# A change to a kernel

A Trainium2 kernel in Tile. Each change is traced through the code before it is run; then its result is given, and at the end why.

## The inputs

From the reference program:

~~~python
D_MODEL = 1024
BATCH = 1
SEQ = 2048
DEPTH = 2
DEC_BATCH = 1
DEC_SEQ = 64
PAST_LEN = 256
CHUNK = 64
HEAD_DIM = 64
N_HEADS_A = 16
N_KV_A = 2
WINDOW_A = 128
PAST_CHUNKS_A = WINDOW_A // CHUNK
N_HEADS_B = 16
PAST_CHUNKS_B = 8
REL_CLIP_B = 128
T5_BUCKETS = 32
T5_MAX_DIST = 128
WIDTH_A = N_HEADS_A * HEAD_DIM
WIDTH_B = N_HEADS_B * HEAD_DIM
IN_A = 2 * WIDTH_A + 2 * N_KV_A * HEAD_DIM
IN_B = 2 * WIDTH_B + 2 * N_HEADS_B * HEAD_DIM
EPS = 1e-6
NEG_INF = -1e30
kernel_name = 'hybrid_streaming_swa_sink_chunkband_step'
_drawn_inputs = setup_inputs
def setup_inputs(seed: int = 0) -> dict:
    key = jax.random.key(seed)
    ks = jax.random.split(key, 20)
    f32 = jnp.float32
    la = min(WINDOW_A, PAST_LEN)
    lb = min(PAST_CHUNKS_B * CHUNK, PAST_LEN)
    nrm = lambda k, shape, s=1.0: (jax.random.normal(k, shape, f32) * s).astype(f32)
    return {
        'x_prompt': nrm(ks[0], (BATCH, SEQ, D_MODEL)),
        'x_sample': nrm(ks[1], (DEC_BATCH, DEC_SEQ, D_MODEL)),
        'cache_k_a': nrm(ks[2], (DEC_BATCH, la, N_KV_A, HEAD_DIM)),
        'cache_v_a': nrm(ks[3], (DEC_BATCH, la, N_KV_A, HEAD_DIM)),
        'cache_k_b': nrm(ks[4], (DEC_BATCH, lb, N_HEADS_B, HEAD_DIM)),
        'cache_v_b': nrm(ks[5], (DEC_BATCH, lb, N_HEADS_B, HEAD_DIM)),
        't5_table': nrm(ks[6], (T5_BUCKETS, N_HEADS_A), 0.3),
        'norm_a': 1.0 + nrm(ks[7], (D_MODEL,), 0.02),
        'w_in_a': nrm(ks[8], (D_MODEL, IN_A), D_MODEL ** -0.5),
        'q_norm_a': 1.0 + nrm(ks[9], (HEAD_DIM,), 0.02),
        'k_norm_a': 1.0 + nrm(ks[10], (HEAD_DIM,), 0.02),
        'sinks_a': nrm(ks[11], (N_HEADS_A,), 0.5),
        'w_out_a': nrm(ks[12], (WIDTH_A, D_MODEL), WIDTH_A ** -0.5),
        'norm_b': 1.0 + nrm(ks[13], (D_MODEL,), 0.02),
        'w_in_b': nrm(ks[14], (D_MODEL, IN_B), D_MODEL ** -0.5),
        'q_norm_b': 1.0 + nrm(ks[15], (HEAD_DIM,), 0.02),
        'k_norm_b': 1.0 + nrm(ks[16], (HEAD_DIM,), 0.02),
        'rel_bias_b': nrm(ks[17], (N_HEADS_B, 2 * REL_CLIP_B + 1), 0.3),
        'w_out_b': nrm(ks[18], (WIDTH_B, D_MODEL), WIDTH_B ** -0.5),
    }
def setup_inputs(seed=0):
    import zlib
    import numpy as np
    out = dict(_drawn_inputs(seed))
    spreads = {}
    factors = {'t5_table': 2.804,
     'norm_a': 2.834,
     'q_norm_a': 8.0,
     'sinks_a': 64.0,
     'norm_b': 2.726,
     'q_norm_b': 8.0,
     'rel_bias_b': 4.377}
    for name, (base, spread) in spreads.items():
        noise = np.random.default_rng([zlib.crc32(name.encode()), seed]).standard_normal(out[name].shape)
        drawn = base * np.exp(spread * noise) if base else spread * noise
        out[name] = __import__('jax').numpy.asarray(drawn.astype(out[name].dtype))
    for name, factor in factors.items():
        out[name] = (out[name] * factor).astype(out[name].dtype)
    return out
~~~

## The kernel

This version passes the check below. Parts that the changes do not touch are left out, as marked.

~~~python
import math
from contextlib import ExitStack
import concourse.bass as bass
import concourse.tile as tile
from concourse import mybir
from concourse.masks import make_identity
from concourse._compat import with_exitstack
F32 = mybir.dt.float32
F32R = mybir.dt.float32r
AF = mybir.ActivationFunctionType
ALU = mybir.AluOpType
AX = mybir.AxisListType
P = 128
D = 1024
KC = 8
SEQ = 2048
TS = 64
TOK = SEQ + TS
UT = 256
NU = SEQ // UT
NT = SEQ // P
NO = 8
OT = TOK // NO
HD = 64
CA = 128
CB = 256
EPS = 1e-6
BIG = 1e30
VL = 383
WB = 3
XB = 3
# ... lines 32 to 65 left out
):
    nc = tc.nc
    cp = ctx.enter_context(tc.tile_pool(name="cp", bufs=1))
    sb = ctx.enter_context(tc.tile_pool(name="sb", bufs=2))
# ... lines 70 to 72 left out
    def const(shape, name, dt=F32):
        return cp.tile(shape, dt, tag=name, name=name)
    def t(tag, shape, bufs=2, dt=F32):
        uid[0] += 1
        return sb.tile(shape, dt, tag=tag, name=f"{tag}_{uid[0]}", bufs=bufs)
    def psum(tag, cols, bufs, pool=None):
# ... lines 79 to 82 left out
    load = nc.sync.dma_start
    store = nc.sync.dma_start
# ... lines 85 to 88 left out
    mhalf = const([P, 4], "mhalf")
    nc.vector.memset(mhalf, -0.5)
    gain = const([P, 2, KC], "gain")
# ... lines 92 to 94 left out
    qsc = const([P, 2], "qsc")
# ... lines 96 to 98 left out
    kgr = const([P, 2, 2 * HD], "kgr")
# ... lines 100 to 106 left out
    def bias_vectors_a():
        oh = t("res", [P, 2 * OT], 2)
# ... lines 109 to 125 left out
    def bias_tile(layer, head, corner):
        b = t("bias", [P, 256], 6)
        src = vec[layer, head, 0, 127:128]
        load(b, bass.AP(tensor=src.tensor, offset=src.offset, ap=[[VL - 1, P], [1, 256]]))
# ... lines 130 to 133 left out
    def copy_caches():
        store(ka_s[0:64, :], ck_a_rows[0][64:128, :])
        store(va_s[0:64, :], ck_a_rows[1][64:128, :])
        store(kb_s[0:192, :], ck_b_rows[0][64:256, :])
        store(vb_s[0:192, :], ck_b_rows[1][64:256, :])
    units = [(u, UT, [(2 * u, 0, P), (2 * u + 1, P, P)]) for u in range(NU)]
# ... lines 140 to 199 stand in the diff
            nc.tensor.matmul(ps[:, 2 * i : 2 * i + 2], part[:, i * P : (i + 1) * P], ones, start=True, stop=True)
        v = t("ms", [P, 4])
        w = len(tiles)
        nc.vector.tensor_scalar(
            v[:, : 2 * w], ps[:, : 2 * w], 1.0 / D, EPS, op0=ALU.mult, op1=ALU.add
        )
        tt = tiles[0][0]
        nc.gpsimd.tensor_tensor(
            rr[layer][:, tt : tt + w],
            v[:, : 2 * w].rearrange("p (i e) -> p i e", e=2)[:, :, 0],
            mhalf[:, :w],
            op=ALU.pow,
        )
    def project(tile_, xc, w, C, res):
# ... lines 214 to 221 stand in the diff
                nc.tensor.matmul(ps[:n, :C], xh[:, k % 2, :n], wl, start=False, stop=False)
                if k > 0:
                    nc.tensor.matmul(ps[:, :C], xh[:, k % 2, :], wh, start=False, stop=k == KC - 1)
                cost = 2 * C / 2400
            else:
                xh, xl = (a[:, k % 2, t0 : t0 + n] for a in (xh, xl))
                nc.tensor.matmul(ps[:n, :C], xh, wh, start=k == 0, stop=False)
                nc.tensor.matmul(ps[:n, :C], xh, wl, start=False, stop=False)
                nc.tensor.matmul(ps[:n, :C], xl, wh, start=False, stop=k == KC - 1)
                cost = 3 * C / 2400
            if k < KC - 1:
# ... lines 233 to 235 left out
    def scaled(layer, tt, n, dst, ps):
# ... lines 237 to 239 left out
        else:
            nc.scalar.activation(dst[:n], ps[n:], AF.Identity, scale=sc[n:])
            nc.vector.scalar_tensor_tensor(dst[:n], ps[:n], sc[:n], dst[:n], op0=ALU.mult, op1=ALU.add)
    def evacuate(layer, tt, n, ps, C, G, b=None):
        a = t("pa", [P, 384], 4)
        scaled(layer, tt, n, a[:, : C - G], ps[:, : C - G])
        if not G:
            return a
        if b is not None:
            scaled(layer, tt, n, b[:, :G], ps[:, C - G : C])
            return a
        b = t("pb", [P, 256], 5)
        scaled(layer, tt, n, b[:, :G], ps[:, C - G : C])
# ... lines 253 to 284 stand in the diff
    KSA = const([P, CB + TS], "KSA", F32R)
    KSB = const([P, CB + TS], "KSB", F32R)
# ... lines 287 to 299 stand in the diff
        if both:
            split_to(KSA[0:64, 0:C], KSA[64:128, 0:C], raw[0:64, :C])
            split_to(KSB[64:128, 0:C], KSB[0:64, 0:C], raw[64:128, :C])
        else:
            r2 = t("bias", [P, 256], 6)
            load(r2[0:64, :C], ktsrc[64:128, :])
            split_to(KSA[0:64, 0:C], KSA[64:128, 0:C], raw[0:64, :C])
            split_to(KSB[0:64, 0:C], KSB[64:128, 0:C], r2[0:64, :C])
        rv = t("bias", [P, 256], 6)
        rvv = rv[:, : C].rearrange("p (c h d) -> p c h d", h=2, d=HD)
        load(rvv, vsrc)
        nt = C // P
        for c in range(nt):
            split_to(VS[:, c, :, 0:HD], VS[:, c, :, HD:P], rvv[:, c])
    def transpose(out, in_):
# ... lines 315 to 325 stand in the diff
            self.jobs.append(j)
        def step(self):
            if self.gen is None:
                self.n += 1
# ... lines 330 to 340 stand in the diff
            c = next(self.gen, None)
            if c is None:
# ... lines 343 to 348 stand in the diff
                pass
    filler = Filler()
    finished = {}
    def layer_a():
        items = []
        st = Item()
        st.w, st.x, st.bias = {}, {}, {}
        def add_unit(qd, unit):
            u, T, tiles = unit
# ... lines 358 to 375 stand in the diff
                    if qd == 0:
# ... lines 377 to 397 stand in the diff
                    if qd == 1 and u == 0 and t0 == 0:
                        bias_vectors_b()
                        copy_caches()
                    yield c
            for it in mine:
                filler.total += 8 * (2 if it.tile[2] < P else 3) * (512 if qd else 768) / 2400
                it.mark = filler.total
            filler.add(prefetch, weights if u == 0 else None, gen)
        for qd in range(4):
            for unit in units[:-2] + [units[-1], units[-2]]:
                add_unit(qd, unit)
        def keys(it, tp):
            tt, t0, n = it.tile
            gk = ksc[:, 0:1]
            if it.unit[0] == NU:
                kd = [a[:, CA : CA + TS] for a in (KSA, KSB)]
            else:
                kd = [a[:, tt * P : (tt + 1) * P] for a in (KA, KB)]
            for kk, rows in zip(kd, halves):
                nc.scalar.activation(kk[0:64], tp[rows], AF.Identity, scale=gk[rows])
            for kk, rows in zip(kd, halves):
                nc.vector.scalar_tensor_tensor(
                    kk[64:128], tp[rows], gk[rows], kk[0:64].bitcast(F32),
# ... lines 421 to 426 stand in the diff
                transpose(tp[:, 2 * n : 3 * n], it.kv[:n, 0:128])
            for j in range(2):
                transpose(tp[:, j * n : (j + 1) * n], it.pr[:n, j * P : (j + 1) * P])
            if it.qd == 0:
                keys(it, tp[:, 2 * n : 3 * n])
            it.q1 = q1 = t("q1", [P, 4, P], 2, F32R)
            it.q2 = q2 = t("q2", [64, 4, P], 2, F32R)
            d1 = [q1.rearrange("p (j e) s -> p j e s", e=2)[:, :, hh, :n] for hh in range(2)]
            d2 = [q2.rearrange("p (j e) s -> p j e s", e=2)[:, :, hh, :n] for hh in range(2)]
# ... lines 436 to 448 stand in the diff
            if qd not in st.bias:
                st.bias[qd] = [bias_tile(0, 4 * qd + h, True) for h in range(4)]
                if qd == 0:
                    load_cache(ckt_a, cv_a, CA, False)
            bias = st.bias[qd]
            kv = qd // 2
            K = (KA, KB)[kv]
            if u == NU:
                K = (KSA, KSB)[kv]
                k0, nk, b0 = 0, CA + TS, 0
                it.vts = [(VS[:, 0, kv], P), (VS[:TS, 1, kv], TS)]
            elif tt == 0:
                k0, nk, b0 = 0, P, P
                it.vts = [(VT[:, 0, kv], P)]
            else:
                k0, nk, b0 = (tt - 1) * P, 2 * P, 0
# ... lines 465 to 467 left out
            for h in range(4):
# ... lines 469 to 471 left out
                nc.tensor.matmul(Sv[h][:n, :nk], it.q1[:, h, :n], keys_, start=True, stop=False)
                nc.tensor.matmul(Sv[h][:n, :nk], it.q2[:, h, :n], keys_[0:64], start=False, stop=True)
            it.nm = nm = t("nm", [P, 4], 3)
            it.sm = sm = t("sm", [P, 4], 3)
            it.pe = []
            for j in range(2):
                p = t("p", [P, 640], 4)
# ... lines 479 to 494 stand in the diff
            nc.gpsimd.tensor_tensor(sm[:n], sm[:n], es[:n], op=ALU.add)
            nc.vector.reciprocal(sm[:n], sm[:n])
            it.G = G = t("G", [P, 256])
            nc.gpsimd.tensor_tensor(
                G[:n].rearrange("p (h d) -> p h d", d=HD),
                it.gate[:n].rearrange("p (h d) -> p h d", d=HD),
                sm[:n].unsqueeze(2).to_broadcast([n, 4, HD]),
                op=ALU.mult,
            )
        def values(it):
            qd = it.qd
# ... lines 506 to 508 left out
            hi, lo = [], []
            for c, (vt, kn) in enumerate(it.vts):
                PT = psum_a("sa", 512, 4)
                for h in range(4):
# ... lines 513 to 519 stand in the diff
                transpose(GT[:, j * n : (j + 1) * n], it.G[:n, j * P : (j + 1) * P])
            it.gt = gate_t(GT[:, : 2 * n].rearrange("p (j s) -> p j s", j=2), n)
        def outputs(it):
            qd = it.qd
            tt, t0, n = it.tile
            hi, lo = it.hi, it.lo
            O = psum("o", 512, 1)
            m = len(it.vts)
            for c, (vt, kn) in enumerate(it.vts):
                nc.tensor.matmul(O[:, : 4 * n], vt, hi[c], start=c == 0, stop=False)
                nc.tensor.matmul(O[:, : 4 * n], vt, lo[c], start=False, stop=c == m - 1)
            finish_pairs(
# ... lines 532 to 534 left out
                og[0][:, 2 * qd : 2 * qd + 2, tt * P : tt * P + n],
            )
            key = 0, it.unit[0]
            finished[key] = finished.get(key, 0) + 1
        def pipeline():
            N = len(items)
            for i in range(-3, N + 1):
                c0 = filler.done
# ... lines 543 to 553 stand in the diff
                filler.to(c0 + 0.95 * (end - c0))
                if 0 <= i - 1:
                    outputs(items[i - 1])
                filler.to(end)
                assert i + 3 >= N or items[i + 3].ready
        return pipeline
    def gate_t(GT, n):
        J = GT.shape[1]
        gt = t("gt", [P, 256], 1)
        gtv = gt[:, : J * n].rearrange("p (j s) -> p j s", j=J)
        nc.scalar.activation(gtv, GT, AF.Identity, scale=0.5)
        return gtv
    def finish_pairs(Ov, gtv, n, dst):
        J = gtv.shape[1]
        o1 = t("o1", [P, 256])
        o1v = o1[:, : J * n].rearrange("p (j s) -> p j s", j=J)
        for hh, rows in enumerate(halves):
            nc.scalar.copy(o1v[rows], Ov[64:128, :, hh, :])
        for hh, rows in enumerate(halves):
# ... lines 573 to 575 left out
    def layer_b():
        its = []
        st = Item()
        st.w, st.x, st.bias = {}, {}, {}
        def add_unit(hp, unit):
            u, T, tiles = unit
            it = Item()
            it.hp, it.unit, it.ready = hp, unit, False
            its.append(it)
            last = u == NU
            cols = slice(2 * hp * HD, (2 * hp + 2) * HD)
# ... lines 587 to 616 stand in the diff
            it.mark = filler.total
            filler.add(prefetch, weights if u == 0 else None, gen)
        for hp in range(8):
# ... lines 620 to 625 stand in the diff
                load_cache(ckt_b[it.hp], cv_b[it.hp], CB, True)
            tp = psum("tp", 512, 1)
            for pr, (tt, t0, n) in zip(it.prs, tiles):
                for j in range(2):
                    transpose(tp[:, j * T + t0 : j * T + t0 + n], pr[:n, j * P : (j + 1) * P])
            it.q1 = q1 = t("q1", [P, 2, UT], 2, F32R)
            it.q2 = q2 = t("q2", [P, UT], 2, F32R)
            if u == NU:
                kd = [a[:, CB : CB + TS] for a in (KSA, KSB)]
            else:
                kd = [a[:, u * UT : (u + 1) * UT] for a in (KA, KB)]
            qt = [tp[r, 0:T] for r in halves]
            kt = [tp[r, T : 2 * T] for r in halves]
# ... lines 639 to 654 stand in the diff
            if hp not in st.bias:
                st.bias[hp] = [bias_tile(1, 2 * hp + e, False) for e in range(2)]
            bias = st.bias[hp][h]
# ... lines 658 to 663 stand in the diff
                it.base = 0 if last else max(tt - 4, 0)
            if last:
                K, k0, nk = (KSA, KSB)[h], 0, CB + TS
                near, b0 = P, 0
            else:
                kt0 = max(tt - 4, 0)
                K, k0, nk = (KA, KB)[h], kt0 * P, (tt - kt0 + 1) * P
                near, b0 = max(nk - 256, 0), 256 - min(nk, 256)
            S = psum_b("sb", 1024, 2)
            rows = halves[h]
            o = 512 - near
            for c0, c1 in ((0, near), (near, nk)):
                if c0 == c1:
                    continue
                kk = K[:, k0 + c0 : k0 + c1]
                dst = S[:n, o + c0 : o + c1]
                nc.tensor.matmul(dst, it.q1[:, h, t0 : t0 + n], kk, start=True, stop=False)
                nc.tensor.matmul(dst, it.q2[rows, t0 : t0 + n], kk[rows], start=False, stop=True)
            nmh = it.nm[:n, 2 * i + h : 2 * i + h + 1]
            if near:
                if nk == 5 * P:
# ... lines 685 to 700 stand in the diff
                it.G = G = t("G", [P, 256])
                for e in range(len(tiles)):
                    nc.gpsimd.tensor_tensor(
                        G[:n, e * P : (e + 1) * P].rearrange("p (h d) -> p h d", d=HD),
                        it.gate[:n, e].rearrange("p (h d) -> p h d", d=HD),
                        it.sm[:n, 2 * e : 2 * e + 2].unsqueeze(2).to_broadcast([n, 2, HD]),
                        op=ALU.mult,
                    )
        def values(it, i, h):
            u, T, tiles = it.unit
# ... lines 711 to 715 left out
            if last:
                sizes, kb = [P, P, TS], 0
# ... lines 718 to 720 left out
            PT = psum_b("sb", 1024, 2)
            PTv = PT.rearrange("p (c x) -> p c x", x=P)
            for c, kn in enumerate(sizes):
                transpose(PTv[:kn, c, :n], it.p[i, h][:n, c * P : c * P + kn])
            full = sum(kn == P for kn in sizes)
            groups = [(0, full, P)]
# ... lines 727 to 737 stand in the diff
            last = u == NU
            n = tiles[0][2]
            sizes = it.sizes
            if h == 0:
                it.O = psum("o", 512, 1)
            else:
                GT = psum("tp", 512, 1)
                for e, (_, t0, _) in enumerate(tiles):
                    transpose(GT[:, t0 : t0 + n], it.G[:n, e * P : (e + 1) * P])
                gt = gate_t(GT[:, :T].rearrange("p (j s) -> p j s", j=1), T)
# ... lines 748 to 758 left out
            for x, (vt, c, kn, q0, q1_) in enumerate(mm):
                dst = it.O[:, h * T + q0 : h * T + q1_]
                nc.tensor.matmul(dst, vt, it.ph[h][:kn, c, q0:q1_], start=x == 0, stop=False)
                nc.tensor.matmul(dst, vt, it.pl[h][:kn, c, q0:q1_], start=False, stop=x == len(mm) - 1)
            if h == 1:
                finish_pairs(
                    it.O[:, : 2 * T].rearrange("p (j e s) -> p j e s", j=1, e=2),
                    gt,
                    T,
                    og[1][:, it.hp : it.hp + 1, u * UT : u * UT + T],
# ... lines 769 to 776 stand in the diff
                c0 = filler.done
                end, near = c0 + PACE_B * len(heads), 1e9
                if x + 2 < len(its):
                    near = its[x + 2].mark
                    end = max(near, min(end, its[x + 3].mark - 1.0 if x + 3 < len(its) else end))
                def goal(s):
# ... lines 783 to 792 stand in the diff
                    if pend is not None:
                        outputs(*pend)
                    pend = nxt
                    goal(2 * y + 2)
# ... lines 797 to 799 left out
                assert x + 2 >= len(its) or its[x + 2].ready
            values(*prev)
            filler.to(filler.done + 2.6)
            if pend is not None:
                outputs(*pend)
            filler.to(filler.done + 2.6)
            outputs(prev[0], prev[2])
        return pipeline
    def output_jobs(layer, half, xin, xout):
# ... lines 809 to 822 stand in the diff
                for m in range(4):
                    if m % 2 == 0:
                        c = 4 * half + m
                        res = t("res", [P, 2 * OT], 2)
                        rv = res.rearrange("p (k s) -> p k s", k=2)
# ... lines 828 to 835 stand in the diff
                        if k < KC - 1:
                            yield 3 * OT / 2400
                    nc.vector.tensor_tensor(rv[:, m % 2], ps[:, :OT], rv[:, m % 2], op=ALU.add)
                    if m % 2:
                        store(xout[:, c : c + 2, o : o + OT], rv)
                    if m == 3:
                        key = ("x1", "y")[layer], j
                        finished[key] = finished.get(key, 0) + 1
                    yield 3 * OT / 2400
            filler.total += 96 * OT / 2400
# ... lines 846 to 848 left out
    with tc.manual_schedule(engines={mybir.EngineType.PE}):
        attend_a = layer_a()
        for half in range(2):
            output_jobs(0, half, x0, x1)
        attend_b = layer_b()
        for half in range(2):
            output_jobs(1, half, x1, y)
        with tc.tile_pool(name="pa", bufs=4, space=bass.MemoryType.PSUM) as scores_pool[0]:
# ... lines 857 to 862 stand in the diff
    (P, 2 * HD),
    (P, 2 * HD),
    (512, D),
    (512, D),
    (P, 2 * HD),
    (P, 2 * HD),
# ... lines 869 to 871 left out
def _t5_onehot():
# ... lines 873 to 878 left out
    oh = np.zeros((32, VL), np.float32)
    oh[b, np.arange(VL)] = 1.0
    return oh
def kernel(**inputs):
# ... lines 883 to 894 left out
    ins = {}
# ... lines 896 to 945 left out
    for name, arr in ins.items():
        arr = np.ascontiguousarray(arr)
        arrays[f"in_{name}_dram"] = arr
        args.append(
            nc.dram_tensor(f"in_{name}_dram", arr.shape, _mybir.dt.from_np(arr.dtype), kind="ExternalInput").ap()
        )
    for i, shape in enumerate(_OUTS):
        args.append(nc.dram_tensor(f"out_{i}_dram", shape, _mybir.dt.float32, kind="ExternalOutput").ap())
# ... lines 954 to 961 left out
~~~

## The check

Each version is built for the chip and then run in the instruction-level simulator with its race detector on. The run must end, and the outputs must be finite and agree with the reference within bounds. A version can fail by a data race, a semaphore race, a deadlock, NaN or inf, wrong values, a read of memory that it has not written, or a refusal by the build. The simulator fills memory that was never written with NaN and refuses most reads of bytes that still belong to an earlier tile. Tile gives a tile its slot at its first write; tiles of one tag take their slots in the order in which the code first writes them, while other ready work may be reordered; a deadlock over slots is found when the kernel is built.

## Change 1, to the kernel above

~~~diff
--- before.py
+++ after.py
@@ -140,60 +140,147 @@
     units.append((NU, TS, [(NT, 0, TS)]))
     og = [dr.tile([P, KC, TOK], F32, tag=n, name=n) for n in ("oga", "ogb")]
     x1 = dr.tile([P, KC, TOK], F32, tag="x1", name="x1")
-    def load_weights(src, C, g):
-        res = []
-        J = 512 // C
-        for c in range(KC // J):
-            raw = t("wraw", [P, 512], WB)
-            rv = raw.rearrange("p (k c) -> p k c", k=J)
-            load(rv, src[c // 2, :, J * (c % 2) : J * (c % 2 + 1), :])
-            wh = t("wh", [P, J, C], 12, F32R)
-            wl = t("wl", [P, J, C], 12, F32R)
-            if g is None:
-                nc.scalar.copy(wh, rv)
-                nc.vector.tensor_tensor(wl, rv, wh.bitcast(F32), op=ALU.subtract)
-            else:
-                for j in range(J):
-                    s = gain[:, g, J * c + j : J * c + j + 1]
-                    nc.scalar.activation(wh[:, j, :], rv[:, j, :], AF.Identity, scale=s)
-                    nc.vector.scalar_tensor_tensor(
-                        wl[:, j, :], rv[:, j, :], s, wh[:, j, :].bitcast(F32),
-                        op0=ALU.mult, op1=ALU.subtract,
+    class Item:
+        pass
+    class Background:
+        def __init__(self):
+            self.queue, self.anchors, self.cost = [], {}, 0.0
+        def put(self, cost, fn):
+            it = Item()
+            it.fn, it.cost = fn, cost
+            self.queue.append(it)
+            self.cost += cost
+            return it
+        def anchor(self, *instructions):
+            for r in instructions:
+                self.anchors[r.ins.engine] = r.ins
+        def run(self, it):
+            if it.fn is None:
+                return
+            fn, it.fn = it.fn, None
+            self.queue.remove(it)
+            self.cost -= it.cost
+            traced = nc.cur_bb.bb.instructions
+            start = len(traced)
+            fn()
+            for x in traced[start:]:
+                a = self.anchors.get(x.engine)
+                if a is not None:
+                    tc.add_manual_dep(
+                        x, a.name,
+                        mybir.DependencyInfo(mybir.DependencyClass.NoSync, mybir.DependencyReason.DATA),
+                        reason="background",
                     )
+        def drain(self, budget):
+            while self.queue and budget > 0:
+                budget -= self.queue[0].cost
+                self.run(self.queue[0])
+        def share(self, least, parts):
+            self.drain(max(least, self.cost / parts))
+    bg = Background()
+    def load_weights(g, *specs):
+        chunks, raws, res = [], [], []
+        for src, C in specs:
+            J = 512 // C
+            for c in range(KC // J):
+                chunks.append((src[c // 2, :, J * (c % 2) : J * (c % 2 + 1), :], C, J, J * c))
+        def fetch():
+            if len(raws) < len(chunks):
+                src, C, J, _ = chunks[len(raws)]
+                raw = t("wraw", [P, 512], WB)
+                rv = raw.rearrange("p (k c) -> p k c", k=J)
+                load(rv, src)
+                raws.append(rv)
+        def split(i, w):
+            def fn():
+                _, C, J, k0 = chunks[i]
+                rv = raws[i]
+                w.h = wh = t("wh", [P, J, C], 12, F32R)
+                w.l = wl = t("wl", [P, J, C], 12, F32R)
+                if g is None:
+                    nc.scalar.copy(wh, rv)
+                    nc.vector.tensor_tensor(wl, rv, wh.bitcast(F32), op=ALU.subtract)
+                else:
+                    for j in range(J):
+                        s = gain[:, g, k0 + j : k0 + j + 1]
+                        nc.scalar.activation(wh[:, j, :], rv[:, j, :], AF.Identity, scale=s)
+                        nc.vector.scalar_tensor_tensor(
+                            wl[:, j, :], rv[:, j, :], s, wh[:, j, :].bitcast(F32),
+                            op0=ALU.mult, op1=ALU.subtract,
+                        )
+                fetch()
+            return fn
+        for _ in range(WB):
+            fetch()
+        ws = []
+        for i, (_, C, J, k0) in enumerate(chunks):
+            if k0 == 0:
+                ws.append([])
+            w = Item()
+            w.item = bg.put(0.66, split(i, w))
             for j in range(J):
-                res.append((wh[:, j, :], wl[:, j, :]))
-        return res
-    def load_act(src, o, T, squares=None, joint=False):
-        res = []
-        for c in range(4):
-            raw = t("xraw", [P, 2 * OT], XB)
-            rv = raw[:, : 2 * T].rearrange("p (k s) -> p k s", k=2)
-            load(rv, src[:, 2 * c : 2 * c + 2, o : o + T])
-            if joint:
-                xh = t("xh", [P, 2, 2 * T], 8, F32R)
-                nc.scalar.copy(xh[:, :, :T], rv)
-                nc.gpsimd.tensor_tensor(xh[:, :, T:], rv, xh[:, :, :T].bitcast(F32), op=ALU.subtract)
-                res.append((xh, None))
-            else:
-                xh = t("xh", [P, 2, T], 8, F32R)
-                xl = t("xl", [P, 2, T], 8, F32R)
-                nc.scalar.copy(xh, rv)
-                nc.gpsimd.tensor_tensor(xl, rv, xh.bitcast(F32), op=ALU.subtract)
-                res.append((xh, xl))
-            if squares is not None:
+                ws[-1].append((w, j))
+        return ws
+    def weights_of(w, k):
+        wt, j = w[k]
+        bg.run(wt.item)
+        return wt.h[:, j, :], wt.l[:, j, :]
+    def load_act(src, o, T, squares=False, joint=False):
+        x = Item()
+        x.parts, x.items, x.squares, x.sum = [], [], [], []
+        raws = []
+        def fetch():
+            c = len(raws)
+            if c < 4:
+                raw = t("xraw", [P, 2 * OT], XB)
+                rv = raw[:, : 2 * T].rearrange("p (k s) -> p k s", k=2)
+                load(rv, src[:, 2 * c : 2 * c + 2, o : o + T])
+                raws.append(rv)
+        def split(c):
+            def fn():
+                if len(raws) <= c:
+                    bg.run(x.squares[c - XB])
+                rv = raws[c]
+                if joint:
+                    xh = t("xh", [P, 2, 2 * T], 8, F32R)
+                    nc.scalar.copy(xh[:, :, :T], rv)
+                    nc.gpsimd.tensor_tensor(xh[:, :, T:], rv, xh[:, :, :T].bitcast(F32), op=ALU.subtract)
+                    x.parts.append((xh, None))
+                else:
+                    xh = t("xh", [P, 2, T], 8, F32R)
+                    xl = t("xl", [P, 2, T], 8, F32R)
+                    nc.scalar.copy(xh, rv)
+                    nc.gpsimd.tensor_tensor(xl, rv, xh.bitcast(F32), op=ALU.subtract)
+                    x.parts.append((xh, xl))
+                if not squares:
+                    fetch()
+            return fn
+        def square(c):
+            def fn():
                 s2 = t("sqx", [P, 2, T], 1)
-                nc.scalar.activation(s2, rv, AF.Square)
+                nc.scalar.activation(s2, raws[c], AF.Square)
                 part = t("sqr", [P, 2 * T if joint else T], 2)
                 nc.vector.tensor_tensor(part[:, :T], s2[:, 0], s2[:, 1], op=ALU.add)
-                if squares:
-                    nc.vector.tensor_tensor(squares[0][:, :T], squares[0][:, :T], part[:, :T], op=ALU.add)
+                if x.sum:
+                    nc.vector.tensor_tensor(x.sum[0][:, :T], x.sum[0][:, :T], part[:, :T], op=ALU.add)
                 else:
-                    squares.append(part)
-        if joint and squares:
-            nc.vector.tensor_copy(squares[0][:, T:], squares[0][:, :T])
-        return res
+                    x.sum.append(part)
+                if joint and c == 3:
+                    nc.vector.tensor_copy(x.sum[0][:, T:], x.sum[0][:, :T])
+                fetch()
+            return fn
+        for _ in range(XB):
+            fetch()
+        for c in range(4):
+            x.items.append(bg.put(0.52, split(c)))
+            if squares:
+                x.squares.append(bg.put(0.7, square(c)))
+        return x
     rr = [const([P, NT + 1], f"rms{l}") for l in range(2)]
-    def token_scales(layer, unit, part):
+    def token_scales(layer, unit, x):
+        for q in x.squares:
+            bg.run(q)
+        part = x.sum[0]
         _, T, tiles = unit
         ps = psum("pj", 512, 2)
         for i, (tt, t0, n) in enumerate(tiles):
@@ -214,8 +301,8 @@
         tt, t0, n = tile_
         ps = psum("pj", 512, 2)
         for k in range(KC):
-            wh, wl = w[k]
-            xh, xl = xc[k // 2]
+            wh, wl = weights_of(w, k)
+            xh, xl = xc.parts[k // 2]
             if xl is None:
                 if k == 0:
                     nc.tensor.matmul(ps[:, :C], xh[:, k % 2, :], wh, start=True, stop=False)
@@ -253,32 +340,41 @@
         return a, b
     def head_norm(n, src):
         H = src.shape[1] // HD
-        sq = t("sq", [P, 256], 2)
-        f = t("f", [P, 4], 3)
-        fv = f[:n, :H]
-        for h in range(H):
-            c = slice(h * HD, (h + 1) * HD)
-            nc.vector.tensor_tensor_reduce(
-                out=sq[:n, c], in0=src[:, c], in1=src[:, c], op0=ALU.mult, op1=ALU.add,
-                scale=1.0, scalar=HD * EPS, accum_out=fv[:, h : h + 1],
-            )
-        nc.gpsimd.tensor_tensor(fv, fv, mhalf[:n, :H], op=ALU.pow)
-        sv = src.rearrange("p (h d) -> p h d", d=HD)
-        nc.vector.tensor_tensor(sv, sv, fv.unsqueeze(2).to_broadcast([n, H, HD]), op=ALU.mult)
+        f = []
+        def squares():
+            sq = t("sq", [P, 256], 2)
+            f.append(t("f", [P, 4], 3))
+            fv = f[0][:n, :H]
+            for h in range(H):
+                c = slice(h * HD, (h + 1) * HD)
+                nc.vector.tensor_tensor_reduce(
+                    out=sq[:n, c], in0=src[:, c], in1=src[:, c], op0=ALU.mult, op1=ALU.add,
+                    scale=1.0, scalar=HD * EPS, accum_out=fv[:, h : h + 1],
+                )
+            nc.gpsimd.tensor_tensor(fv, fv, mhalf[:n, :H], op=ALU.pow)
+        def scale():
+            fv = f[0][:n, :H]
+            sv = src.rearrange("p (h d) -> p h d", d=HD)
+            nc.vector.tensor_tensor(sv, sv, fv.unsqueeze(2).to_broadcast([n, H, HD]), op=ALU.mult)
+        return [bg.put(0.15 * H, squares), bg.put(0.1 * H, scale)]
     def gate(n, g):
-        W = g.shape[1]
-        e = t("sq", [P, 256], 2)
-        nc.scalar.activation(e[:n, :W], g, AF.Tanh, scale=0.5)
-        nc.vector.scalar_tensor_tensor(g, e[:n, :W], 1.0, g, op0=ALU.add, op1=ALU.mult)
+        def fn():
+            W = g.shape[1]
+            e = t("sq", [P, 256], 2)
+            nc.scalar.activation(e[:n, :W], g, AF.Tanh, scale=0.5)
+            nc.vector.scalar_tensor_tensor(g, e[:n, :W], 1.0, g, op0=ALU.add, op1=ALU.mult)
+        return [bg.put(0.3, fn)]
     def split_v(n, src, vt):
         sv = src.rearrange("p (h d) -> p h d", d=HD)
         nc.scalar.copy(vt[:n, :, 0:HD], sv)
         nc.gpsimd.tensor_tensor(vt[:n, :, HD:P], sv, vt[:n, :, 0:HD].bitcast(F32), op=ALU.subtract)
     def store_kv(layer, n, kn, v, kdst, vdst):
-        ko = t("ko", [P, 2 * HD], 1)
-        nc.gpsimd.tensor_tensor(ko[:n], kn, kgr[:n, layer, :], op=ALU.mult)
-        store(kdst, ko[:n])
-        store(vdst, v)
+        def fn():
+            ko = t("ko", [P, 2 * HD], 1)
+            nc.gpsimd.tensor_tensor(ko[:n], kn, kgr[:n, layer, :], op=ALU.mult)
+            store(kdst, ko[:n])
+            store(vdst, v)
+        return bg.put(0.1, fn)
     KA = const([P, SEQ], "KA", F32R)
     KB = const([P, SEQ], "KB", F32R)
     VT = const([P, NT, 2, P], "VT", F32R)
@@ -287,13 +383,14 @@
     VS = const([P, 3, 2, P], "VS", F32R)
     def split_to(dst_hi, dst_lo, src, scale=None):
         if scale is None:
-            nc.scalar.copy(dst_hi, src)
-            nc.vector.tensor_tensor(dst_lo, src, dst_hi.bitcast(F32), op=ALU.subtract)
+            a = nc.scalar.copy(dst_hi, src)
+            b = nc.vector.tensor_tensor(dst_lo, src, dst_hi.bitcast(F32), op=ALU.subtract)
         else:
-            nc.scalar.activation(dst_hi, src, AF.Identity, scale=scale)
-            nc.vector.scalar_tensor_tensor(
+            a = nc.scalar.activation(dst_hi, src, AF.Identity, scale=scale)
+            b = nc.vector.scalar_tensor_tensor(
                 dst_lo, src, scale, dst_hi.bitcast(F32), op0=ALU.mult, op1=ALU.subtract
             )
+        return a, b
     def load_cache(ktsrc, vsrc, C, both):
         raw = t("bias", [P, 256], 6)
         load(raw[:, :C], ktsrc)
@@ -315,11 +412,10 @@
         n = in_.shape[0]
         nc.tensor.transpose(out, in_, ident[:n, :n])
     halves = [slice(0, 64), slice(64, 128)]
-    class Item:
-        pass
     class Filler:
         def __init__(self):
             self.jobs, self.n, self.gen, self.done, self.total = [], -1, None, 0.0, 0.0
+            self.attending = False
         def add(self, prefetch, weights, gen):
             j = Item()
             j.prefetch, j.weights, j.gen = prefetch, weights, gen
@@ -330,11 +426,13 @@
                 if self.n >= len(self.jobs):
                     return False
                 if self.n == 0:
-                    self.jobs[0].prefetch()
+                    self.x = self.jobs[0].prefetch()
                     self.jobs[0].weights()
+                for q in self.x.items:
+                    bg.run(q)
                 if self.n + 1 < len(self.jobs):
                     nxt = self.jobs[self.n + 1]
-                    nxt.prefetch()
+                    self.x = nxt.prefetch()
                     if nxt.weights is not None:
                         nxt.weights()
                 self.gen = self.jobs[self.n].gen()
@@ -343,6 +441,8 @@
                 self.gen = None
                 return self.step()
             self.done += c
+            if not self.attending:
+                bg.drain(0.6 * c)
             return True
         def to(self, mark):
             while self.done < mark - 0.01 and self.step():
@@ -358,18 +458,19 @@
             mine = []
             for tl in tiles:
                 it = Item()
-                it.qd, it.unit, it.tile, it.ready = qd, unit, tl, False
+                it.qd, it.unit, it.tile, it.ready, it.todo = qd, unit, tl, False, []
                 mine.append(it)
             items.extend(mine)
             def prefetch():
-                sqs = [] if qd == 0 else None
-                st.x[qd, u] = load_act(x0, u * UT, T, sqs, T == TS), sqs
+                st.x[qd, u] = x = load_act(x0, u * UT, T, qd == 0, T == TS)
+                return x
             def weights():
                 if qd == 0:
-                    st.wkv = load_weights(w_kv_a, 256, 0)
-                st.w[qd] = load_weights(w_qg_a[qd], 512, 0)
+                    st.wkv, st.w[0] = load_weights(0, (w_kv_a, 256), (w_qg_a[0], 512))
+                else:
+                    (st.w[qd],) = load_weights(0, (w_qg_a[qd], 512))
             def gen():
-                xc, sqs = st.x.pop((qd, u))
+                xc = st.x.pop((qd, u))
                 for it in mine:
                     tt, t0, n = it.tile
                     last = u == NU
@@ -377,21 +478,20 @@
                         out = []
                         c = yield from project(it.tile, xc, st.wkv, 256, out)
                         if t0 == 0:
-                            token_scales(0, unit, sqs[0])
+                            token_scales(0, unit, xc)
                         it.kv = pr = evacuate(0, tt, n, out[0], 256, 0)
                         kn, v = pr[:n, 0:128], pr[:n, 128:256]
-                        head_norm(n, kn)
                         split_v(n, v, VS[:, 1] if last else VT[:, tt])
+                        it.todo = head_norm(n, kn)
                         if last:
-                            store_kv(0, n, kn, v, ka_s[64:128, :], va_s[64:128, :])
+                            it.todo.append(store_kv(0, n, kn, v, ka_s[64:128, :], va_s[64:128, :]))
                         elif tt == NT - 1:
-                            store_kv(0, n, kn, v, ka_p, va_p)
+                            it.todo.append(store_kv(0, n, kn, v, ka_p, va_p))
                         yield c
                     out = []
                     c = yield from project(it.tile, xc, st.w[qd], 512, out)
                     it.pr, it.gate = evacuate(0, tt, n, out[0], 512, 256)
-                    head_norm(n, it.pr[:n, 0:256])
-                    gate(n, it.gate[:n])
+                    it.todo += head_norm(n, it.pr[:n, 0:256]) + gate(n, it.gate[:n])
                     it.ready = True
                     if qd == 0 and u == 0 and t0 == 0:
                         bias_vectors_a()
@@ -421,6 +521,8 @@
                     op0=ALU.mult, op1=ALU.subtract,
                 )
         def queries(it):
+            for q in it.todo:
+                bg.run(q)
             n = it.tile[2]
             tp = psum("tp", 512, 1)
             if it.qd == 0:
@@ -436,13 +538,18 @@
             src = [tp[r, : 2 * n].rearrange("p (j s) -> p j s", j=2) for r in halves]
             for hh, rows in enumerate(halves):
                 nc.scalar.activation(d1[hh][rows], src[hh], AF.Identity, scale=qsc[rows, 0:1])
-            for hh, rows in enumerate(halves):
-                nc.vector.scalar_tensor_tensor(
-                    d2[hh], src[hh], qsc[rows, 0:1], d1[hh][rows].bitcast(F32),
-                    op0=ALU.mult, op1=ALU.subtract,
-                )
-                nc.vector.tensor_copy(d1[hh][halves[1 - hh]], d1[hh][rows].bitcast(F32))
+            def low(hh, rows):
+                def fn():
+                    nc.vector.scalar_tensor_tensor(
+                        d2[hh], src[hh], qsc[rows, 0:1], d1[hh][rows].bitcast(F32),
+                        op0=ALU.mult, op1=ALU.subtract,
+                    )
+                    nc.vector.tensor_copy(d1[hh][halves[1 - hh]], d1[hh][rows].bitcast(F32))
+                return fn
+            it.todo = [bg.put(0.6, low(hh, rows)) for hh, rows in enumerate(halves)]
         def scores(it):
+            for q in it.todo:
+                bg.run(q)
             qd = it.qd
             u = it.unit[0]
             tt, t0, n = it.tile
@@ -479,16 +586,17 @@
                 pv = p[:, :512].rearrange("p (h k) -> p h k", h=2)
                 it.pe.append(pv)
                 for h in (2 * j, 2 * j + 1):
-                    nc.vector.tensor_tensor_reduce(
+                    mi = nc.vector.tensor_tensor_reduce(
                         out=Sv[h][:n, :nk], in0=Sv[h][:n, :nk], in1=bias[h][:n, b0 : b0 + nk],
                         op0=ALU.add, op1=ALU.min, scale=1.0,
                         scalar=nsink[:n, 4 * qd + h : 4 * qd + h + 1], accum_out=nm[:n, h : h + 1],
                     )
                 for h in (2 * j, 2 * j + 1):
-                    nc.scalar.activation(
+                    ex = nc.scalar.activation(
                         pv[:n, h % 2, :nk], Sv[h][:n, :nk], AF.Exp,
                         scale=-1.0, bias=nm[:n, h : h + 1], accum_out=sm[:n, h : h + 1],
                     )
+            bg.anchor(mi, ex)
             es = t("es", [P, 4], 3)
             nc.gpsimd.tensor_tensor(es[:n], nm[:n], sink[:n, 4 * qd : 4 * qd + 4], op=ALU.add)
             nc.scalar.activation(es[:n], es[:n], AF.Exp)
@@ -513,7 +621,7 @@
                     transpose(PT[:kn, h * n : (h + 1) * n], it.pe[h // 2][:n, h % 2, c * P : c * P + kn])
                 hi.append(ph[:kn, 2 * c : 2 * c + 2, :].rearrange("p a b -> p (a b)")[:, : 4 * n])
                 lo.append(pl[:kn, 2 * c : 2 * c + 2, :].rearrange("p a b -> p (a b)")[:, : 4 * n])
-                split_to(hi[c], lo[c], PT[:kn, : 4 * n])
+                bg.anchor(*split_to(hi[c], lo[c], PT[:kn, : 4 * n]))
             it.hi, it.lo = hi, lo
             GT = psum("tp", 512, 1)
             for j in range(2):
@@ -543,11 +651,14 @@
                 end = c0 + 5.2
                 if i + 3 < N:
                     end = max(items[i + 3].mark, c0 + AVG_A)
+                filler.attending = i >= 0
                 if 0 <= i < N:
                     scores(items[i])
+                    bg.share(1.0, 4)
                 filler.to(c0 + 0.3 * (end - c0))
                 if 0 <= i - 1:
                     values(items[i - 1])
+                    bg.share(1.0, 4)
                 filler.to(c0 + 0.9 * (end - c0))
                 if 0 <= i + 2 < N:
                     queries(items[i + 2])
@@ -587,30 +698,29 @@
             def prefetch():
                 for j in range(NO):
                     assert finished["x1", j] == 2 or j * OT >= u * UT + T
-                sqs = [] if hp == 0 else None
-                st.x[hp, u] = load_act(x1, u * UT, T, sqs, T == TS), sqs
+                st.x[hp, u] = x = load_act(x1, u * UT, T, hp == 0, T == TS)
+                return x
             def weights():
-                st.w[hp] = load_weights(w_in_b[hp], 512, 1)
+                (st.w[hp],) = load_weights(1, (w_in_b[hp], 512))
             def gen():
-                xc, sqs = st.x.pop((hp, u))
-                it.prs = []
+                xc = st.x.pop((hp, u))
+                it.prs, it.todo = [], []
                 it.gate = t("pb", [P, 2, P], 5)
                 for e, (tt, t0, n) in enumerate(tiles):
                     out = []
                     c = yield from project((tt, t0, n), xc, st.w[hp], 512, out)
                     if hp == 0 and e == 0:
-                        token_scales(1, unit, sqs[0])
+                        token_scales(1, unit, xc)
                     pr = evacuate(1, tt, n, out[0], 512, P, it.gate[:, e])
                     it.prs.append(pr)
                     v, kn = pr[:n, 256:384], pr[:n, 128:256]
-                    head_norm(n, pr[:n, 0:256])
                     split_v(n, v, VS[:, 2] if last else VT[:, tt])
-                    gate(n, it.gate[:n, e])
+                    it.todo += head_norm(n, pr[:n, 0:256]) + gate(n, it.gate[:n, e])
                     if last:
-                        store_kv(1, n, kn, v, kb_s[192:256, cols], vb_s[192:256, cols])
+                        it.todo.append(store_kv(1, n, kn, v, kb_s[192:256, cols], vb_s[192:256, cols]))
                     elif tt >= NT - 4:
                         o = (tt - (NT - 4)) * P
-                        store_kv(1, n, kn, v, kb_p[o : o + P, cols], vb_p[o : o + P, cols])
+                        it.todo.append(store_kv(1, n, kn, v, kb_p[o : o + P, cols], vb_p[o : o + P, cols]))
                     it.ready = e == len(tiles) - 1
                     yield c
             filler.total += 8 * (6 if T == UT else 2) * 512 / 2400
@@ -620,6 +730,8 @@
             for unit in units[:-2] + [units[-1], units[-2]]:
                 add_unit(hp, unit)
         def queries(it):
+            for q in it.todo:
+                bg.run(q)
             u, T, tiles = it.unit
             gk = ksc[:, 1:2]
             if u == 1:
@@ -639,16 +751,19 @@
             for hh, rows in enumerate(halves):
                 nc.scalar.activation(q1[rows, hh, :T], qt[hh], AF.Identity, scale=qsc[rows, 1:2])
                 nc.scalar.activation(kd[hh][rows], kt[hh], AF.Identity, scale=gk[rows])
-            for hh, rows in enumerate(halves):
-                nc.vector.scalar_tensor_tensor(
-                    q2[rows, :T], qt[hh], qsc[rows, 1:2], q1[rows, hh, :T].bitcast(F32),
-                    op0=ALU.mult, op1=ALU.subtract,
-                )
-                nc.vector.scalar_tensor_tensor(
-                    kd[hh][halves[1 - hh]], kt[hh], gk[rows], kd[hh][rows].bitcast(F32),
-                    op0=ALU.mult, op1=ALU.subtract,
-                )
-                nc.vector.tensor_copy(q1[halves[1 - hh], hh, :T], q1[rows, hh, :T].bitcast(F32))
+            def low(hh, rows):
+                def fn():
+                    nc.vector.scalar_tensor_tensor(
+                        q2[rows, :T], qt[hh], qsc[rows, 1:2], q1[rows, hh, :T].bitcast(F32),
+                        op0=ALU.mult, op1=ALU.subtract,
+                    )
+                    nc.vector.scalar_tensor_tensor(
+                        kd[hh][halves[1 - hh]], kt[hh], gk[rows], kd[hh][rows].bitcast(F32),
+                        op0=ALU.mult, op1=ALU.subtract,
+                    )
+                    nc.vector.tensor_copy(q1[halves[1 - hh], hh, :T], q1[rows, hh, :T].bitcast(F32))
+                return fn
+            it.todo = [bg.put(1.0, low(hh, rows)) for hh, rows in enumerate(halves)]
         def scores(it, i, h):
             u, T, tiles = it.unit
             hp = it.hp
@@ -658,6 +773,8 @@
             last = u == NU
             tt, t0, n = tiles[i]
             if i == 0 and h == 0:
+                for q in it.todo:
+                    bg.run(q)
                 it.sm = t("sm", [P, 4], 3)
                 it.nm = t("nm", [P, 4], 3)
                 it.p, it.ph, it.pl = {}, {}, {}
@@ -685,16 +802,17 @@
                     nc.vector.memset(S[64:128, o : o + 64], BIG)
                 nc.vector.tensor_reduce(nmh, S[:n, o:512], axis=AX.X, op=ALU.min)
             nv = S[:n, 512 : o + nk]
-            nc.vector.tensor_tensor_reduce(
+            mi = nc.vector.tensor_tensor_reduce(
                 out=nv, in0=nv, in1=bias[:n, b0 : b0 + nk - near],
                 op0=ALU.add, op1=ALU.min, scale=1.0,
                 scalar=nmh if near else 3e38, accum_out=nmh,
             )
             it.p[i, h] = p = t("p", [P, 640], 4)
-            nc.scalar.activation(
+            ex = nc.scalar.activation(
                 p[:n, :nk], S[:n, o : o + nk], AF.Exp,
                 scale=-1.0, bias=nmh, accum_out=it.sm[:n, 2 * i + h : 2 * i + h + 1],
             )
+            bg.anchor(mi, ex)
             if i == len(tiles) - 1 and h == 1:
                 w = 2 * len(tiles)
                 nc.vector.reciprocal(it.sm[:n, :w], it.sm[:n, :w])
@@ -727,11 +845,11 @@
             if last:
                 groups.append((2, 1, TS))
             for c, m, kn in groups:
-                split_to(
+                bg.anchor(*split_to(
                     it.ph[h][:kn, kb + c : kb + c + m, t0 : t0 + n],
                     it.pl[h][:kn, kb + c : kb + c + m, t0 : t0 + n],
                     PTv[:kn, c : c + m, :n],
-                )
+                ))
             it.sizes = sizes
         def outputs(it, h):
             u, T, tiles = it.unit
@@ -769,8 +887,10 @@
                 )
                 finished[1, u] = finished.get((1, u), 0) + 1
         def pipeline():
+            filler.attending = False
             filler.to(its[1].mark)
             queries(its[0])
+            filler.attending = True
             prev = pend = None
             for x, it in enumerate(its):
                 heads = [(i, h) for h in range(2) for i in range(len(it.unit[2]))]
@@ -783,10 +903,12 @@
                     filler.to(c0 + min((end - c0) * s / (2 * len(heads)), (near - c0) * s / 4))
                 for y, (i, h) in enumerate(heads):
                     scores(it, i, h)
+                    bg.share(0.7, 8)
                     goal(2 * y + 1)
                     nxt = None
                     if prev is not None:
                         values(*prev)
+                        bg.share(0.7, 8)
                         if prev[1] == len(prev[0].unit[2]) - 1:
                             nxt = prev[0], prev[2]
                     prev = it, i, h
@@ -809,14 +931,15 @@
         st = Item()
         st.x = {}
         def weights():
-            st.w = load_weights((w_o_a, w_o_b)[layer][half], 512, None)
+            (st.w,) = load_weights(None, ((w_o_a, w_o_b)[layer][half], 512))
         def add_unit(j):
             o = j * OT
             def prefetch():
                 for u, T, tiles in units:
                     if u * UT < o + OT and u * UT + T > o:
                         assert finished[layer, u] == (4 * len(tiles), 8)[layer]
-                st.x[j] = load_act(og[layer], o, OT)
+                st.x[j] = x = load_act(og[layer], o, OT)
+                return x
             def gen():
                 oc = st.x.pop(j)
                 w = st.w
@@ -828,8 +951,8 @@
                         load(rv, xin[:, c : c + 2, o : o + OT])
                     ps = psum("pj", 512, 2)
                     for k in range(KC):
-                        oh, ol = (a[:, k % 2, :] for a in oc[k // 2])
-                        wh, wl = (a[:, m * P : (m + 1) * P] for a in w[k])
+                        oh, ol = (a[:, k % 2, :] for a in oc.parts[k // 2])
+                        wh, wl = (a[:, m * P : (m + 1) * P] for a in weights_of(w, k))
                         nc.tensor.matmul(ps[:, :OT], wh, oh, start=k == 0, stop=False)
                         nc.tensor.matmul(ps[:, :OT], wh, ol, start=False, stop=False)
                         nc.tensor.matmul(ps[:, :OT], wl, oh, start=False, stop=k == KC - 1)
@@ -857,6 +980,7 @@
             attend_a()
         with tc.tile_pool(name="pb", bufs=2, space=bass.MemoryType.PSUM) as scores_pool[0]:
             attend_b()
+        filler.attending = False
         filler.to(filler.total)
 _OUTS = [
     (P, KC, TOK),
~~~

### Trace

1. Hunks, in order.
 - `Background`: a FIFO of closures. `run` puts a NoSync edge from each traced instruction to the last anchor on its engine.
 - `load_weights`: tags `wraw` (3), `wh`/`wl` (12). Splits are queued and raws fetched one per split.
 - `load_act`: `xraw` (3), `xh`/`xl` (8), `sqx` (1), `sqr` (2). Splits and squares are queued.
 - `token_scales`, `project`: force squares and weights.
 - `head_norm`, `gate`, `store_kv`: queued, on `sq`, `f`, `ko`, `pa`, `pb`.
 - `split_to` returns its instructions.
 - `Filler`: keeps `self.x`, forces its items, drains when not attending.
 - Layer A and layer B: `it.todo`, deferred `low` reading PSUM `tp` (1 slot), anchors in scores and values, `share`.
 - Output jobs: the new forms. Tail: `attending = False`.

2. Weights, qd 0: specs (256, 512) give J=2 with 4 chunks, then J=1 with 8, so 12 `wh` tiles, as many as slots. Three raws are fetched first, and split i ends in `fetch()`. At split 0 raws 0..2 exist; at split 5 raws 0..7; at split 11 all 12, and `if len(raws) < len(chunks)` stops further fetches. `k0` is `J * c`, so chunk 3 of kv has k0=6 and gain columns 6 and 7, as before. `k0 == 0` begins a list for each spec. kv gets 4*2 entries and qg 8, which `w[k]` indexes with k 0..7. Both FIFO drain and forced use run chunks in rising order, so no `raws[i]` is missing.

3. Can two loads of weights interleave on `wraw`? The next `weights()` is called when the last job of a group starts. The first job of that group already called `weights_of` for all eight k, so every old split and fetch is traced.
 New `wh` tiles may be traced before the last matmuls on old ones. They wait for those matmuls, while nothing those matmuls need waits on the new splits. The block is one-way.

4. Activations without squares: each split calls `fetch()`, and with three raws already there split 0 fetches raw 3, the last. `for q in self.x.items: bg.run(q)` precedes the next prefetch, so all four `parts` exist before `gen`. At n == 0, `self.x` is job 0's, run before it is replaced. At the last job it holds that job's own items, and `if it.fn is None: return` skips any already run.
 `xh` holds at most four tiles for the current job and four for the next.

5. With squares the fetch sits in `square`. Forced splits 0,1,2 find their raws; split 3 finds `len(raws) == 3` and runs `x.squares[0]`, which fetches raw 3. The nested call makes its instructions receive the anchor edge twice. A repeated edge adds no new ordering; whether the builder minds a duplicate is not shown.
 Squares 1..3 may then still be unrun while the next job's raws are allocated. Does that close a loop? The new load waits for square 1's read. Square 1 needs `sqx`, `sqr` and its raw, none of which comes from the new load. `token_scales` forces the rest before reading `x.sum[0]`.

6. `sqr` has 2 slots: the sum holds one and each part uses the other. If the next job's square 1 is drained before the current `token_scales`, its part waits for the sum's matmuls on PE. The current job's own squares are earlier in the FIFO, so those matmuls do not wait on it. The joint copy to `[:, T:]` comes at c == 3, after the last add, as it must for `part[:, i * P...]` of the short unit.

7. Normalization: `squares` creates `f[0]` and `scale` reads it; both list order and queue order keep them so. In layer A `it.todo` is kn norm, optional store, query norm, gate. The store follows the scaling of `kn`. In layer B the store follows `head_norm(n, pr[:n, 0:256])`, which covers kn at 128:256. v is never scaled by these, so the immediate `split_v` is sound. `queries` runs the whole list before its transposes, and G reads the gate later, in scores.

8. Now `tp`, one slot. In A, iteration i calls `queries(items[i+2])`, whose `low` may stay queued. Iteration i+1 runs scores(i+1), share, values(i), where `GT = psum("tp", 512, 1)` needs the slot still held for `low`(i+2). PE order is manual, so could GT wait on `low` while `low` waits on an anchor behind GT?
 The anchor when `low` runs is the scores(i+1) reduction if drained by the first share, or the `split_to` of values(i) if drained after values. That `bg.anchor(*split_to(...))` is traced before GT, and its PT transposes precede GT on PE. At the latest, scores(i+2) begins with `for q in it.todo: bg.run(q)`, before it issues matmuls or moves the anchor. No cycle forms.

9. B: `low` is forced in scores at i == 0, h == 0, again before that call's anchor. GT comes in `outputs` with h == 1. For four heads, the last head's values run at the next item's y=0 and its outputs at y=1, after the forcing. The call site of `queries(its[x+1])` is left out. Placed at the end of an item, or within it after y=1, no GT lies between it and the force. A placement before y=1's outputs would be different, and is not shown.

10. Data of `low`: `d1`, `d2`, `src`, `kd` are locals of one call, and hh, rows are bound by arguments. The parts of q1/q2 and the low key rows that `low` writes are read only by scores matmuls, which follow. In B the key columns of unit x+1 are not read by the remaining scores of unit x, so deferral exposes nothing. Operands are those of the former code, with at most one PSUM input each.

11. Slots of `pa` (4): queries(i+2) is traced before item i+4's evacuations in the usual pacing, and the filler marks are unchanged, since `done` adds the same costs. `sq`, `f`, `sqx` are used by queued work in FIFO order as far as the lines show. No tag grew.

12. DRAM: a later fetch of `og` or `x1` is traced after the same asserted producers. Those regions are written once, so a later read sees the same bytes.
 At the end, every todo is forced by queries or scores, every weight by use, and every square by `token_scales`. No output store can stay in the queue.

13. Direction of the edge: `add_manual_dep(x, a.name, ...)` puts background x after anchor a, and a is always traced earlier. NoSync on the same engine replaces no tracked semaphore dependency, since reads and writes are still tracked.

14. Weighing: no certain fault was found. The riskiest access is the deferred `low` read of the single `tp` slot, closed by the forcing loop at the head of scores and by anchors that precede GT. Remaining doubt is a slot deadlock at build through the unseen place of B's queries, or through duplicate edges. The forecast is a pass.

Verdict before the run: it passes the check (chance of passing: 78 in 100).

### Result

The version passed the check.

## Why change 1 passed

A near version deadlocked:

~~~text
DeadlockException: Deadlock detected!
Tile xraw_21_147 (needed by I-148, InstDMACopy from kernel.py::232) is waiting for a slot of tag 'xraw' of pool 'sb' (bufs=3); all of that tag's slots are held by xraw_10_125, xraw_11_127, xraw_12_129.
Tile wraw_27_160 (needed by I-161, InstDMACopy from kernel.py::191) is waiting for a slot of tag 'wraw' of pool 'sb' (bufs=3); all of that tag's slots are held by wraw_7_119, wraw_8_121, wraw_9_123.
If the tiles on a line above must be live at the same time, raise bufs= for their tag or give some of them another tag.
  line 1073, in kernel: with _tile.TileContext(nc, schedule_with_timeline_sim=True) as tc:
~~~

From that version to this one (the hunks that bear on the fault; 4 others are left out):

~~~diff
--- before.py
+++ after.py
@@ -179,19 +179,21 @@
             self.drain(max(least, self.cost / parts))
     bg = Background()
-    def load_weights(src, C, g):
-        res = []
-        J = 512 // C
-        n = KC // J
-        raws = []
+    def load_weights(g, *specs):
+        chunks, raws, res = [], [], []
+        for src, C in specs:
+            J = 512 // C
+            for c in range(KC // J):
+                chunks.append((src[c // 2, :, J * (c % 2) : J * (c % 2 + 1), :], C, J, J * c))
         def fetch():
-            c = len(raws)
-            if c < n:
+            if len(raws) < len(chunks):
+                src, C, J, _ = chunks[len(raws)]
                 raw = t("wraw", [P, 512], WB)
                 rv = raw.rearrange("p (k c) -> p k c", k=J)
-                load(rv, src[c // 2, :, J * (c % 2) : J * (c % 2 + 1), :])
+                load(rv, src)
                 raws.append(rv)
-        def split(c, w):
+        def split(i, w):
             def fn():
-                rv = raws[c]
+                _, C, J, k0 = chunks[i]
+                rv = raws[i]
                 w.h = wh = t("wh", [P, J, C], 12, F32R)
                 w.l = wl = t("wl", [P, J, C], 12, F32R)
@@ -211,10 +213,13 @@
         for _ in range(WB):
             fetch()
-        for c in range(n):
+        ws = []
+        for i, (_, C, J, k0) in enumerate(chunks):
+            if k0 == 0:
+                ws.append([])
             w = Item()
-            w.item = bg.put(0.66, split(c, w))
+            w.item = bg.put(0.66, split(i, w))
             for j in range(J):
-                res.append((w, j))
-        return res
+                ws[-1].append((w, j))
+        return ws
     def weights_of(w, k):
         wt, j = w[k]
@@ -422,9 +427,11 @@
                     return False
                 if self.n == 0:
-                    self.jobs[0].prefetch()
+                    self.x = self.jobs[0].prefetch()
                     self.jobs[0].weights()
+                for q in self.x.items:
+                    bg.run(q)
                 if self.n + 1 < len(self.jobs):
                     nxt = self.jobs[self.n + 1]
-                    nxt.prefetch()
+                    self.x = nxt.prefetch()
                     if nxt.weights is not None:
                         nxt.weights()
@@ -456,13 +463,13 @@
             items.extend(mine)
             def prefetch():
-                st.x[qd, u] = load_act(x0, u * UT, T, qd == 0, T == TS)
+                st.x[qd, u] = x = load_act(x0, u * UT, T, qd == 0, T == TS)
+                return x
             def weights():
                 if qd == 0:
-                    st.wkv = load_weights(w_kv_a, 256, 0)
-                st.w[qd] = load_weights(w_qg_a[qd], 512, 0)
+                    st.wkv, st.w[0] = load_weights(0, (w_kv_a, 256), (w_qg_a[0], 512))
+                else:
+                    (st.w[qd],) = load_weights(0, (w_qg_a[qd], 512))
             def gen():
                 xc = st.x.pop((qd, u))
-                for q in xc.items:
-                    bg.run(q)
                 for it in mine:
                     tt, t0, n = it.tile
~~~

The rule comes from the statement of the check: Tile gives slots at first write, and tiles of one tag are first written in code order. The easiest break was a `fetch()` left to a queued split while a later consumer had already taken the three slots.

In the near version, `load_weights` was called twice for job 0. Its initial loops therefore placed raws for both `w_kv_a` and `w_qg_a[0]` before any split. Counting `t()` calls gives 1-3 for job 0's `xraw`, 4-6 for kv, 7-9 for qg and 10-12 for job 1's `xraw`. This matches the holders `wraw_7..9` and `xraw_10..12`. Job 0's three splits and the forced square use 13-20, so `xraw_21` is its own fourth raw. `wraw_27` is likely kv's fourth.

Job 1's `xh` tiles must follow job 0's fourth `xh`, which needs `xraw_21`. So the holders cannot release. The same holds for qg's `wh` behind kv's fourth.

Here `for q in self.x.items: bg.run(q)` runs before `self.x = nxt.prefetch()`, and split 3 runs `bg.run(x.squares[c - XB])`. All four raws thus precede the next job's. The single `chunks` list puts kv's four raws before qg's.

On a chip. No chip run of this version is shown, and a pass in the simulator leaves that open.

The trace in hindsight. Steps 2 to 5 carry the pass, but only in part. Step 2 shows one rising list of 12 chunks. Step 3 shows that later weight loads follow all old fetches. Step 5 shows split 3 pulling raw 3. Step 4 quotes the deciding loop but draws only that "all four `parts` exist before `gen`", not that slots are taken in order.

Step 14 ranks the `tp` read as riskiest, while the near failure lay in `xraw` and `wraw`.



Step 9 rested on the left-out call of `queries`, and step 11 on "usual pacing", a guess. The pass settles the doubts about a build deadlock there and about duplicate edges, for this build only.

To carry over. When loads are split into an initial batch plus fetches issued by queued work, check for each tag that every fetch of one consumer is traced before the first fetch of the next, and follow what frees the held slots.
